# A change to a kernel

A Trainium2 kernel in raw Bass. Each change is traced through the code before it is run; then its result is given, and at the end why.

## The inputs

From the reference program:

~~~python
D_MODEL = 1024
BATCH = 1
SEQ = 1024
DEPTH = 4
DEC_BATCH = 8
DEC_SEQ = 1
PAST_LEN = 1024
PAGE_SIZE = 128
N_MIXERS = 3
N_LAYERS_A = (DEPTH + 2) // 3
N_LAYERS_B = (DEPTH + 1) // 3
N_LAYERS_C = DEPTH // 3
NORM_EPS = 1e-6
LN_EPS = 1e-5
A_EXPAND = 2
D_A = A_EXPAND * D_MODEL
CHUNK = 128
A_GROUPS = 4
HEAD_DIM = 64
N_HEADS = D_MODEL // HEAD_DIM
N_KV_HEADS = N_HEADS // 8
Q_PER_KV = N_HEADS // N_KV_HEADS
WINDOW = 128
ROPE_THETA = 10000.0
D_RNN = D_MODEL
C_BLOCKS = 4
C_BLOCK_W = D_RNN // C_BLOCKS
CONV_W = 4
LRU_C = 8.0
kernel_name = 'hybrid_gmlp_swa_rglru_decode_step'
~~~

The reference program's inputs, by name, type and shape:

~~~text
x_prompt: float32 [1, 1024, 1024]
x_sample: float32 [8, 1, 1024]
cache_b_k: float32 [1, 8, 128, 2, 64]
cache_b_v: float32 [1, 8, 128, 2, 64]
state_c_conv: float32 [1, 8, 3, 1024]
state_c_h: float32 [1, 8, 1024]
norm_pre: float32 [4, 1024]
norm_post: float32 [4, 1024]
a_w_in: float32 [2, 1024, 6144]
a_ln_g: float32 [2, 2048]
a_ln_b: float32 [2, 2048]
a_w_s: float32 [2, 4, 128, 128]
a_b_s: float32 [2, 4, 128]
a_w_out: float32 [2, 2048, 1024]
b_w_in: float32 [1, 1024, 2304]
b_sinks: float32 [1, 16]
b_w_out: float32 [1, 1024, 1024]
c_w_in: float32 [1, 1024, 2048]
c_conv_w: float32 [1, 4, 1024]
c_conv_b: float32 [1, 1024]
c_w_a: float32 [1, 4, 256, 256]
c_b_a: float32 [1, 1024]
c_w_x: float32 [1, 4, 256, 256]
c_b_x: float32 [1, 1024]
c_lam: float32 [1, 1024]
c_w_out: float32 [1, 1024, 1024]
~~~

## The kernel

This version passes the check below. Parts that the changes do not touch are left out, as marked.

~~~python
from contextlib import ExitStack
import numpy as np
import concourse.bass as bass
from concourse import mybir
F32 = mybir.dt.float32
F32R = mybir.dt.float32r
ALU = mybir.AluOpType
ACT = mybir.ActivationFunctionType
AX = mybir.AxisListType
P = 128
D = 1024
KT = D // P
# ... lines 13 to 16 left out
CW = NT // CH
# ... lines 18 to 20 left out
NH, HD, NKV = 16, 64, 2
WIN = 128
NBLK = T // WIN
CONV = 4
NEG = -1e30
W_RING = 3
SCALE = HD ** -0.5
# ... lines 28 to 37 left out
        at = self.unit, self.result
# ... lines 39 to 57 left out
def build(nc, io):
    with ExitStack() as ctx:
# ... lines 60 to 67 left out
        def at(name, offset, shape, dtype=F32):
# ... lines 69 to 90 left out
        ident = keep("ident", [P, P])
# ... lines 92 to 105 left out
        ps = ctx.enter_context(nc.psum_tensor("ps", [P, 8, 512], F32))
# ... lines 107 to 122 left out
        for i, kind in enumerate("abca"):
# ... lines 124 to 168 left out
            if kind == "b":
# ... lines 170 to 184 left out
                L.mask = at(n + "mask", o, [P, 2, 2 * WIN]); o += 4 * WIN * 4
# ... lines 186 to 198 left out
                L.sc = at(n + "sc", sq_at, [P, 2, 4, 2 * WIN])
                L.pt = at(n + "pt", a_at, [P, 2, 2, 4 * P])
                o = H_AT + KT * TILE
                L.kc = at(n + "kc", o, [P, NS, WIN + 1]); o += NS * (WIN + 1) * 4
                L.vc = at(n + "vc", o, [P, NS, P]); o += 4096
                L.qz = at(n + "qz", o, [P, NS, 32]); o += 1024
                L.ss = at(n + "ss", o, [P, 2, WIN + 1]); o += 2 * (WIN + 1) * 4
# ... lines 206 to 264 left out
        def part(c):
            return slice(c * CW, (c + 1) * CW)
# ... lines 267 to 270 left out
        for L in layers:
# ... lines 272 to 289 left out
        def _(sp):
# ... lines 291 to 296 left out
            def x_load(c, g):
                ks = slice(g * KT // X_PARTS[c], (g + 1) * KT // X_PARTS[c])
# ... lines 299 to 330 left out
            for L, prev in zip(layers, [None] + layers):
                while u < L.u1:
# ... lines 333 to 352 left out
                    if L.kind == "b" and u == L.u0 + 5:
                        sp.wait_ge(*L.k_rot.at(1))
                        sp.dma_start(io["kp"], L.kf[:, T - WIN:T]).then_inc(L.kout.sem, 16)
                        sp.dma_start(io["ks"][:, WIN - 1, :], L.kf[:, T:NT]).then_inc(L.kout.sem, 16)
                        sp.dma_start(io["ks"][:, 0:WIN - 1, :], io["kct"][:, 1:WIN, :]).then_inc(L.kout.sem, 16)
                        sp.dma_start(io["vs"][:, 0:WIN - 1, :], io["vct"][:, 1:WIN, :]).then_inc(L.kout.sem, 16)
                    if L.kind == "b" and u == L.u0 + 8:
                        sp.wait_ge(*L.vtok_done.at(2))
                        sp.dma_start(io["vp"], L.vtok[:, NBLK, :]).then_inc(L.kout.sem, 16)
                        sp.dma_start(io["vs"][:, WIN - 1, :], L.v8[0:NS, :]).then_inc(L.kout.sem, 16)
                    u += 1
            for c in range(CH):
                for g in range(2):
                    ks = slice(g * KT // 2, (g + 1) * KT // 2)
# ... lines 367 to 370 left out
        def _(pool):
            def normals(L):
                for i in range(STEPS):
                    pool.wait_ge(*L.Rq.at(i + 1))
                    nc.gpsimd.tensor_tensor(L.sc[:, i % 2], L.sc[:, i % 2],
                                            L.rq[:, i % 2].rearrange("p (h o) -> p h o", o=1).to_broadcast([P, 4, 2 * WIN]),
# ... lines 377 to 385 left out
        def _(pe):
            def product(slot, w, hi, lo, ready=None, free=None, between=None):
                for k in range(KT):
                    if ready is not None:
                        pe.wait_ge(*ready(k))
                    for t, (wt, mv) in enumerate(((w_hi, hi), (w_hi, lo), (w_lo, hi))):
                        for ch in range(CH):
                            mm = nc.tensor.matmul(ps[:, 3 * slot + ch, 0:CW], wt[:, w, k, :],
                                                  mv[:, k, ch * CW:(ch + 1) * CW],
                                                  start=(k == 0 and t == 0), stop=(k == KT - 1 and t == 2))
                    if free is not None:
                        mm.then_inc(free, 1)
                    if between is not None and k < KT - 1:
                        between(k)
                return mm
            def unit(w, slot, u, r, hi, lo, ready=None, free=None, between=None):
# ... lines 402 to 404 left out
                mm = product(slot, w, hi, lo, ready, free, between)
                if free is not None:
                    nc.tensor.drain().then_inc(result, 3)
                else:
                    mm.then_inc(result, 3)
            def piece_of(slot, u, ch, hi, lo):
                for k in range(KT):
                    for t, (wt, mv) in enumerate(((w_hi, hi), (w_hi, lo), (w_lo, hi))):
                        mm = nc.tensor.matmul(ps[:, 3 * slot + ch, 0:CW], wt[:, u % W_RING, k, :], mv[:, k, part(ch)],
                                              start=(k == 0 and t == 0), stop=(k == KT - 1 and t == 2))
                return mm
# ... lines 416 to 448 left out
            def first_pair(L, prev):
                u, r = L.u0, L.r0
                def products(j, k, c):
                    for t, (wt, mv) in enumerate(((w_hi, L.h_hi), (w_lo, L.h_hi), (w_hi, L.h_lo))):
                        if t == 2:
                            pe.wait_ge(*L.h_done.at(KT * c + k + 1))
                        mm = nc.tensor.matmul(ps[:, 3 * j + c, 0:CW], wt[:, (u + j) % W_RING, k, :], mv[:, k, part(c)],
                                              start=(k == 0 and t == 0), stop=(k == KT - 1 and t == 2))
                    return mm
                def square_sum(k, c):
# ... lines 459 to 464 left out
                    mm = nc.tensor.matmul(ps[:, 7 - c % 2, 0:CW], ones[:, :], square_place(c, k), start=(k == 0), stop=(k == KT - 1))
                    mm.then_inc(*((L.ssq_mm.sem, 1) if k == KT - 1 else (L.sq_used.sem, 1)))
                pe.wait_ge(w_lo_done, u + 1)
                for c in range(CH):
# ... lines 469 to 471 left out
                    if c == 0:
                        for k in range(KT):
                            pe.wait_ge(*L.hi_done.at(k + 1))
                            mm = products(0, k, 0)
                            if k == KT - 1:
                                mm.then_inc(result, 1)
                            square_sum(k, 0)
                        pe.wait_ge(w_lo_done, u + 2)
                        for k in range(KT):
                            mm = products(1, k, 0)
                        mm.then_inc(result, 1)
                        if prev is not None:
                            post(prev, 2)
                    else:
                        for k in range(KT):
                            pe.wait_ge(*L.hi_done.at(KT * c + k + 1))
                            for j in range(2):
                                mm = products(j, k, c)
                                if k == KT - 1:
                                    mm.then_inc(result, 1)
# ... lines 492 to 494 left out
            def layer_a(L):
# ... lines 496 to 501 left out
                def turn(m):
                    pe.wait_ge(*L.vst.at(m + 1))
                    pe.wait_ge(*L.y_done.at(m)) if not (m == 0) else pe.wait_ge(*L.stat.at(2 * CH))
                    for b in range(NBLK):
                        mm = nc.tensor.transpose(ps[:, 6 + b // 4, (b % 4) * P:(b % 4 + 1) * P],
                                                 L.vstage[:, b * P:(b + 1) * P], ident[:, :])
                    mm.then_inc(L.vT.sem, 1)
                def mixing(m, g):
                    pe.wait_ge(*L.vt_done.at(m + 1))
                    for b in range(NBLK):
                        mm = nc.tensor.matmul(ps[:, 6 + b // 4, (b % 4) * P:(b % 4 + 1) * P], vt[:, b, :], L.ws[:, g, :],
                                              start=True, stop=True)
                    mm.then_inc(L.mix.sem, 1)
# ... lines 515 to 525 left out
                unit((u + 1) % W_RING, 1, u + 1, r + 1, L.h_hi, L.h_lo, between=sums_between)
                def body(m, g):
                    unit((2 * m + u) % W_RING, 0, 2 * m + u, r + 2 * m, L.h_hi, L.h_lo)
                    turn(m - 1)
                    unit((2 * m + u + 1) % W_RING, 1, 2 * m + u + 1, r + 1 + 2 * m, L.h_hi, L.h_lo,
                         free=L.h_free.sem if m == MA - 1 else None)
                    mixing(m - 1, g)
                pe.wait_ge(*L.ws_done.at(1))
                body(1, 0)
                for g in range(4):
                    for m in range(max(2, 4 * g + 1), min(MA, 4 * g + 5)):
                        body(m, g)
                u, r = u + 2 * MA, r + 2 * MA
                first = L.y_hi, Tiles([(L.y_lo, k) for k in range(KT)])
                unit(u % W_RING, 0, u, r, *first, lambda k: L.y_low.at(k + 1))
                unit((u + 1) % W_RING, 1, u + 1, r + 1, *first)
                turn(MA - 1)
                unit((u + 2) % W_RING, 0, u + 2, r + 2, *first)
                mixing(MA - 1, 3)
                unit((u + 3) % W_RING, 1, u + 3, r + 3, *first)
                later_units(2, KT, u, r, *first)
                u, r = u + KT, r + KT
                second = (Tiles([(L.y_hi_x, k) if k < A_EARLY else (L.y_hi, k) for k in range(KT)]),
                          Tiles([(L.y_lo, KT + k) for k in range(KT)]))
                units(LAST, u, r, *second, lambda k: L.y_low.at(KT + k + 1))
                last_pair(L, *second)
            class Tiles:
                def __init__(self, places):
                    self.places = places
                def __getitem__(self, key):
                    a, k, c_ = key
                    t, m = self.places[k]
                    return t[a, m, c_]
            def layer_b(L):
                u, r = L.u0, L.r0
                pe.wait_ge(*L.vf_done.at(1))
                pe.wait_ge(*L.root.at(CH))
                for b in range(NBLK):
                    mm = nc.tensor.transpose(ps[:, 6 + b // 4, (b % 4) * P:(b % 4 + 1) * P],
                                             L.vf[:, b * P:(b + 1) * P], ident[:, :])
                mm.then_inc(L.v_tr.sem, 1)
                unit((u + 4) % W_RING, 0, u + 4, r + 4, L.h_hi, L.h_lo)
                pe.wait_ge(*L.vtok_done.at(1))
                nc.tensor.transpose(ps[0:NS, 6, 0:P], L.vf[:, T:NT], ident[:, :]).then_inc(L.v_tr.sem, 1)
                unit((u + 5) % W_RING, 1, u + 5, r + 5, L.h_hi, L.h_lo)
                def piece(p):
                    w, ch = u + piece_unit(p), p % 3
                    if ch == 0:
                        pe.wait_ge(w_lo_done, w + 1)
                    if p >= 2:
                        pe.wait_ge(*L.piece_read.at(p - 1))
                    else:
                        pe.wait_ge(evac[0], 3 * ((r + 6) // 2))
                    for k in range(KT):
                        for t, (wt, mv) in enumerate(((w_hi, L.h_hi), (w_hi, L.h_lo), (w_lo, L.h_hi))):
                            mm = nc.tensor.matmul(ps[:, p % 2, 0:CW], wt[:, w % W_RING, k, :], mv[:, k, part(ch)],
                                                  start=(k == 0 and t == 0), stop=(k == KT - 1 and t == 2))
                    mm.then_inc(result, 1)
                def scores(i):
                    qd, n = divmod(i, NBLK)
                    if n == 0:
                        pe.wait_ge(*L.rotated.at(2 * qd + 2))
                    if i == 0:
                        pe.wait_ge(*L.kset.at(1))
                        pe.wait_ge(evac[0], 3 * ((r + 6) // 2))
                        pe.wait_ge(evac[1], 3 * ((r + 6) // 2))
                    else:
                        pe.wait_ge(*L.B.at(i))
                    for t in range(2):
                        for half in range(2):
                            rows = slice(HD * half, HD * half + HD)
                            mm = nc.tensor.matmul(ps[:, 2 + half, t * 2 * WIN:(t + 1) * 2 * WIN],
                                                  L.q[rows, 2 * qd + t, n * WIN:(n + 1) * WIN],
                                                  L.kd[rows, qd // 2, n * WIN:(n + 2) * WIN], start=True, stop=True)
                    mm.then_inc(L.S.sem, 1)
                def turns(i):
                    pe.wait_ge(*L.C.at(i + 1))
                    if i:
                        pe.wait_ge(*L.PC.at(i))
                    for h in range(4):
                        for sb_ in range(2):
                            mm = nc.tensor.transpose(ps[:, 4 + sb_, h * P:(h + 1) * P],
                                                     L.sc[:, i % 2, h, sb_ * WIN:(sb_ + 1) * WIN], ident[:, :])
                    mm.then_inc(L.TP.sem, 1)
                def values(i):
                    qd, n = divmod(i, NBLK)
                    kv = qd // 2
                    pe.wait_ge(*L.PC.at(i + 1))
                    if i >= 2:
                        pe.wait_ge(*L.Dy.at(i - 1))
                    else:
                        pe.wait_ge(*L.vtok_done.at(2))
                    for sb_ in range(2):
                        for half in range(2):
                            mm = nc.tensor.matmul(ps[HD * half:HD * half + HD, 6, (i % 2) * 2 * WIN:(i % 2 + 1) * 2 * WIN],
                                                  L.vtok[:, n + sb_, HD * kv:HD * kv + HD],
                                                  L.pt[:, i % 2, sb_, half * 2 * WIN:(half + 1) * 2 * WIN],
                                                  start=(sb_ == 0), stop=(sb_ == 1))
                    mm.then_inc(L.PV.sem, 1)
                def out_part(j, ch, ks):
                    w, slot = u + 18 + j, j % 2
                    for k in ks:
                        for t, (wt, mv) in enumerate(((w_hi, L.y_hi), (w_hi, L.y_lo), (w_lo, L.y_hi))):
                            mm = nc.tensor.matmul(ps[:, 3 * slot + ch, 0:CW], wt[:, w % W_RING, k, :], mv[:, k, ch * CW:(ch + 1) * CW],
                                                  start=(k == 0 and t == 0), stop=(k == KT - 1 and t == 2))
                    return mm
                def sample_scores():
                    pe.wait_ge(*L.zs.at(1))
                    for b in range(NS):
                        j, g = divmod(b, 4)
                        mm = nc.tensor.matmul(ps[32 * g:32 * g + 32, 7, j * (WIN + 1):(j + 1) * (WIN + 1)],
                                              L.qz[:, b, :], L.kc[:, b, :], start=True, stop=True)
                    mm.then_inc(L.ssS.sem, 1)
                def sample_turns():
                    pe.wait_ge(*L.ssN.at(1))
                    for j in range(2):
                        nc.tensor.transpose(ps[:, 7, j * P:(j + 1) * P], L.ss[:, j, 0:WIN], ident[:, :])
                    nc.tensor.matmul(ps[0:NS, 7, 2 * P:2 * P + NH], L.last[:, :], L.sel[:, 0:NH], start=True, stop=True
                                     ).then_inc(L.ssT.sem, 1)
                def sample_values():
                    pe.wait_ge(*L.ssP.at(1))
                    o = 2 * P + NH
                    nc.tensor.matmul(ps[:, 7, o:o + P], L.v8[0:NS, :], L.zo[0:NS].rearrange("p a b -> p (a b)"),
                                     start=True, stop=False)
                    for b in range(NS):
                        j, g = divmod(b, 4)
                        mm = nc.tensor.matmul(ps[:, 7, o + b * NH:o + (b + 1) * NH], L.vc[:, b, :],
                                              L.pts[:, j, 32 * g:32 * g + NH], start=False, stop=(b == NS - 1))
                    mm.then_inc(L.ssO.sem, 1)
                piece(0)
                scores(0)
                for i in range(STEPS):
                    if i + 1 < STEPS:
                        scores(i + 1)
                    now = list(piece_range(i))
                    for p in now[:1]:
                        piece(p)
                    if i:
                        values(i - 1)
                    for p in now[1:]:
                        piece(p)
                    if i == 25:
                        pe.wait_ge(w_lo_done, u + 19)
                        pe.wait_ge(*L.piece_read.at(36))
                        pe.wait_ge(*L.Lo.at(24))
                        out_part(0, 0, range(0, 6))
                    if i == 26:
                        sample_scores()
                    if i == 27:
                        out_part(0, 1, range(0, 6))
                    if i == 28:
                        sample_turns()
                    if i == 30:
                        sample_values()
                    if i == STEPS - 1:
                        pe.wait_ge(*L.Lo.at(27))
                        out_part(0, 0, range(6, KT))
                    turns(i)
                pe.wait_ge(*L.Lo.at(30))
                out_part(0, 1, range(6, KT))
                values(STEPS - 1)
                pe.wait_ge(w_lo_done, u + 20)
                pe.wait_ge(*L.B.at(STEPS))
# ... lines 689 to 697 left out
            def layer_c(L):
# ... lines 699 to 704 left out
                def gate_unit(n):
# ... lines 706 to 709 left out
                    for q in range(4):
                        slot = (first + q) % 2
                        pe.wait_ge(evac[slot], 3 * ((first + q) // 2))
                        for i in range(2):
                            for t, (wt, mv) in enumerate(((w_hi, L.xc_hi[:, i]), (w_hi, L.xc_lo[i]), (w_lo, L.xc_hi[:, i]))):
                                for ch in range(CH):
                                    mm = nc.tensor.matmul(ps[:, 3 * slot + ch, 0:CW], wt[:, u_ % W_RING, 2 * q + i, :],
                                                          mv[:, ch * CW:(ch + 1) * CW],
                                                          start=(i == 0 and t == 0), stop=(i == 1 and t == 2))
                        mm.then_inc(result, 3)
# ... lines 720 to 736 left out
        def _(act):
            act.dma_start(g_pre[:], io["g_pre"]).then_inc(gains, 16)
            act.dma_start(ident[:, :], io["ident"]).then_inc(consts, 16)
# ... lines 740 to 747 left out
            def cross(prev, L):
# ... lines 749 to 786 left out
                nc.scalar.preload_act_table_set("natural_log_exp_and_others")
# ... lines 788 to 840 left out
            def layer_a(L):
# ... lines 842 to 875 left out
                nc.scalar.preload_act_table_set("natural_log_exp_and_others")
# ... lines 877 to 930 left out
            def layer_b(L):
                def swap(src):
                    for a in range(4):
                        b = a ^ 1
                        rows, other = slice(32 * a, 32 * a + 32), slice(32 * b, 32 * b + 32)
                        act.dma_start(L.sw[rows, :], src(other)).then_inc(L.sw_done.sem, 16)
                act.wait_ge(*L.in_done.at(1))
                swap(lambda rows: L.kf[rows, :])
                def q_swap(j, m):
                    act.wait_ge(*L.in_done.at(j + 1))
                    act.wait_ge(*L.rotated.at(m))
                    swap(lambda rows: L.q[rows, m, :])
# ... lines 943 to 956 left out
                for kv in range(2):
                    for half in range(2):
                        nc.scalar.activation(L.kd[64 * half:64 * half + 64, kv, P:P + NT], L.kf[64 * kv:64 * kv + 64, :], ACT.Copy)
                nc.scalar.drain().then_inc(L.kset.sem, 1)
                q_swap(3, 1)
                w_high(L.u0 + 5)
                for m in range(2):
                    silu(4 + m, m)
                    w_high(L.u0 + 6 + m)
                def exps(i):
                    p = i % 2
                    act.wait_ge(*L.B.at(i + 1))
                    for h in range(4):
                        nc.scalar.activation(L.sc[:, p, h, :], L.sc[:, p, h, :], ACT.Exp, bias=L.mx[:, p, 1, h:h + 1],
                                             accum_out=L.mx[:, p, 2, h:h + 1])
                    nc.scalar.activation(L.mx[:, p, 3, :], L.mx[:, p, 3, :], ACT.Exp)
                    nc.scalar.drain().then_inc(L.X.sem, 1)
                def copies(i):
                    act.wait_ge(*L.TP.at(i + 1))
                    if i >= 2:
                        act.wait_ge(*L.PV.at(i - 1))
                    nc.scalar.activation(L.pt[:, i % 2], ps[:, 4:6, :], ACT.Copy).then_inc(L.PC.sem, 1)
                def highs(i):
                    qd, n = divmod(i, NBLK)
                    cols = slice(n * WIN, (n + 1) * WIN)
                    act.wait_ge(*L.Dy.at(i + 1))
                    nc.scalar.activation(L.y_hi[:, 2 * qd:2 * qd + 2, cols], L.gate[:, 2 * qd:2 * qd + 2, cols], ACT.Copy
                                         ).then_inc(L.Hh.sem, 1)
                exps(0)
                for i in range(STEPS):
                    if i:
                        copies(i - 1)
                    if i + 1 < STEPS:
                        exps(i + 1)
                    if i:
                        highs(i - 1)
                    for j in units_ended(i):
                        unit_end(j)
                    if i == 24:
                        act.wait_ge(result, 3 * (L.r0 + 18))
                        act.dma_start(L.kc[:, :, 0:WIN], io["kcb"]).then_inc(L.at_in.sem, 16)
                        act.dma_start(L.vc[:], io["vct"].rearrange("b s f -> s b f")).then_inc(L.at_in.sem, 16)
                    if i == 27:
                        act.wait_ge(*L.ssE.at(1))
                        nc.scalar.activation(L.ss[:], L.ss[:], ACT.Exp)
                        nc.scalar.activation(L.sm[:, 2], L.sm[:, 2], ACT.Exp)
                        nc.scalar.drain().then_inc(L.ssX.sem, 1)
                copies(STEPS - 1)
                act.wait_ge(*L.ssY.at(1))
                nc.scalar.activation(L.y_hi[:, :, T:NT], L.ys[:], ACT.Copy).then_inc(L.ssH.sem, 1)
                highs(STEPS - 1)
                act.wait_ge(*L.kout.at(16 * 6))
                act.wait_ge(*L.y_lo_done.at(1))
                x_back(L)
                out_single(L, L.r0 + 2 * KT + 2)
            def layer_c(L):
                act.wait_ge(consts, 16 * n_consts)
                nc.scalar.activation(L.sp[:, 0], cvec[:, 7], ACT.Abs)
                nc.scalar.drain()
                nc.scalar.activation(L.sp[:, 0], L.sp[:, 0], ACT.Exp, scale=-1.0).then_inc(L.sp_e.sem, 1)
                def y_high(m):
                    act.wait_ge(*L.y_done.at(m + 1))
                    nc.scalar.activation(L.y_hi[:, m, :], L.it[:, m % 2, :], ACT.Copy).then_inc(L.y_hi_done.sem, 1)
                def square_root(m):
                    nc.scalar.activation(L.rc[m % 2][:], L.rc[m % 2][:], ACT.Sqrt).then_inc(L.root2.sem, 1)
                def silu(m):
                    act.wait_ge(*L.in_done.at(m + 1))
                    nc.scalar.activation(L.gate[:, m, :], L.gate[:, m, :], ACT.Silu).then_inc(L.g_act.sem, 1)
                def conv_high(n):
                    act.wait_ge(*L.conv_done.at(2 * n + 2))
                    for t in range(2):
                        nc.scalar.activation(L.xc_hi[:, t, :], L.xc[:, 2 * n + t, :], ACT.Copy).then_inc(L.xh.sem, 1)
                def gate(m, q, dst, vec):
                    res = L.gate_result(m, q)
                    act.wait_ge(result, 3 * (res + 1))
                    nc.scalar.activation(chunks(dst[:, m % 2, :]), psum_result(res % 2), ACT.Sigmoid, bias=cvec[:, vec, m:m + 1])
                    nc.scalar.drain().then_inc(evac[res % 2], 3)
                for m in range(2, KT):
                    w_high(L.u0 + 2 + m)
                    if m == 4:
                        conv_high(0)
                act.wait_ge(*L.sp_done.at(1))
                def r_gate(m):
                    if m >= 2:
                        act.wait_ge(*L.used.at(m - 1))
                    gate(m, 0, L.rt, 5)
                def i_gate(m):
                    if m >= 2:
                        act.wait_ge(*L.y_lo_done.at(m - 1))
                    gate(m, 1, L.it, 6)
                    nc.scalar.drain().then_inc(L.sig.sem, 1)
                def tanh(m):
                    nc.scalar.activation(L.rc[m % 2][:], L.rt[:, m % 2, :], ACT.Tanh, scale=L.sp[:, 1, m:m + 1])
                def exp(m):
                    nc.scalar.activation(L.rt[:, m % 2, :], L.rt[:, m % 2, :], ACT.Exp, scale=L.sp[:, 2, m:m + 1])
                    nc.scalar.drain().then_inc(L.th.sem, 1)
                def multiplier(m):
                    act.wait_ge(*L.pm.at(m + 1))
                    square_root(m)
                def both(func, m):
                    func(m)
                    func(m + 1)
                for n in range(4):
                    m = 2 * n
                    if n:
                        silu(m - 1)
                    r_gate(m)
                    i_gate(m)
                    if n:
                        w_high(L.u0 + KT + 3 * n + 1)
                    r_gate(m + 1)
                    if n:
                        y_high(m - 1)
                    i_gate(m + 1)
                    w_high(L.u0 + KT + 3 * n + 2)
                    both(tanh, m)
                    both(exp, m)
                    if n < 3:
                        conv_high(n + 1)
                    both(multiplier, m)
                    w_high(L.u0 + KT + 3 * n + 3)
                    silu(m)
                    y_high(m)
                silu(KT - 1)
                y_high(KT - 1)
                w_high(L.u0 + KT + 13)
                out_single(L, L.r0 + KT + 24)
            for L, prev in zip(layers, [None] + layers):
                cross(prev, L)
                (layer_a if L.kind == "a" else layer_b if L.kind == "b" else layer_c)(L)
            cross(layers[-1], None)
        @block.vector
        def _(dve):
            V = nc.vector
            V.memset(zero[:], 0.0)
            V.memset(ones[:], 1.0)
            V.memset(eps[:, 0:1], 1e-6)
            V.memset(eps[:, 1:2], 1e-5)
            V.drain().then_inc(setup, 1)
            dve.wait_ge(gains, 16)
            def w_low(u):
                if u < N_UNITS:
                    dve.wait_ge(w_hi_done, u + 1)
                    V.tensor_tensor(w_lo[:, u % W_RING], w_raw[:, u % W_RING], w_hi[:, u % W_RING], ALU.subtract
                                    ).then_inc(w_lo_done, 1)
            def cross(prev, L):
                def out_add(j, c):
                    dve.wait_ge(result, pair_done(prev.r1 - 2, j, c))
                    acc = prev.acc[:, LAST + j, part(c)]
                    V.tensor_tensor(acc, ps[:, 3 * j + c, 0:CW], acc, ALU.add)
                    V.drain().then_inc(evac[j], 1)
                    V.drain().then_inc(prev.acc_done.sem, 1)
                def out_sum(c):
                    dve.wait_ge(*prev.ysq_done.at(LAST + 2 * c + 1))
                    V.tensor_tensor(ssq[:, part(c)], ssq[:, part(c)], sqt[:, part(c)], ALU.add).then_inc(prev.yssq_done.sem, 1)
                def low(c, k):
                    if L is not None:
                        dve.wait_ge(*L.hi_done.at(KT * c + k + 1))
                        V.scalar_tensor_tensor(L.h_lo[:, k, part(c)], x[:, k, part(c)], g_pre[:, L.i, k:k + 1], L.h_hi[:, k, part(c)],
                                               ALU.mult, ALU.subtract).then_inc(L.h_done.sem, 1)
                def tiles(c, ks):
                    for k in ks:
                        if prev is not None:
# ... lines 1120 to 1133 left out
                            if k:
                                low(c, k - 1)
                            if k == KT - 1:
                                V.drain()
                                low(c, k)
                        else:
                            low(c, k)
# ... lines 1141 to 1145 left out
                if prev is None:
                    w_low(0)
                    tiles(0, range(0, 2))
                    w_low(1)
                    tiles(0, range(2, KT))
                else:
# ... lines 1152 to 1155 left out
                    if L is not None:
                        w_low(L.u0)
# ... lines 1158 to 1169 left out
                    if L is not None:
                        w_low(L.u0 + 1)
# ... lines 1172 to 1175 left out
                if L is not None:
                    first_reads(0)
                    w_low(L.u0 + 2)
                tiles(2, range(KT))
                if L is not None:
                    first_reads(1)
                    first_reads(2)
                    w_low(L.u0 + 3)
# ... lines 1184 to 1193 left out
            def yssq(L):
                for m in range(LAST):
# ... lines 1196 to 1198 left out
                    w_low(L.u1 - KT + m + 2)
            def layer_a(L):
# ... lines 1201 to 1206 left out
                def read_v(m, j):
# ... lines 1208 to 1216 left out
                    if m >= 2:
                        w_low(L.u0 + m + 2)
# ... lines 1219 to 1224 left out
                def read_u(m):
                    read(L.tmp[:, 0, :], 0, 2 * m + (r + 1))
                    V.drain().then_inc(L.in_done.sem, 1)
                    w_low(L.u0 + MA + 2 * m + 2)
                def read_g(m):
                    read(L.tmp[:, 1, :], 1, 2 * m + (r + 2))
                    V.drain().then_inc(L.in_done.sem, 1)
# ... lines 1232 to 1254 left out
                def out_low(first, end):
                    for m in range(first, end):
                        w_low(L.u0 + 3 * MA + m + 2)
# ... lines 1258 to 1265 left out
                read_g(0)
                w_low(L.u0 + MA + 3)
# ... lines 1268 to 1273 left out
                def body(m, g):
# ... lines 1275 to 1281 left out
                    read_g(m)
                    mixed(m - 1, g)
                    w_low(L.u0 + MA + 2 * m + 3)
# ... lines 1285 to 1301 left out
                for m in range(LAST):
# ... lines 1303 to 1309 left out
                    w_low(L.u1 - KT + m + 2)
            def layer_b(L):
# ... lines 1312 to 1330 left out
                for m in range(2):
# ... lines 1332 to 1334 left out
                    w_low(L.u0 + 4 + m)
# ... lines 1336 to 1340 left out
                w_low(L.u0 + 6)
# ... lines 1342 to 1346 left out
                w_low(L.u0 + 7)
                def cols(n):
                    return slice(n * WIN, (n + 1) * WIN)
# ... lines 1350 to 1360 left out
                def maxima(i):
# ... lines 1362 to 1364 left out
                    for h in range(4):
                        half, t = divmod(h, 2)
                        V.tensor_tensor_reduce(L.sc[:, p, h, :], ps[:, 2 + half, t * 2 * WIN:(t + 1) * 2 * WIN],
# ... lines 1368 to 1379 left out
                def outputs(i):
# ... lines 1381 to 1385 left out
                    V.tensor_tensor(g, ps[:, 6, (i % 2) * 2 * WIN:(i % 2 + 1) * 2 * WIN].rearrange("p (t n) -> p t n", t=2), g, ALU.mult
# ... lines 1387 to 1392 left out
                W1 = WIN + 1
                def sample_keys():
                    V.memset(L.qz[:], 0.0)
                    V.drain()
                    for kv in range(2):
                        for half in range(2):
                            V.tensor_copy(L.qz[HD * kv:HD * kv + HD, :, 8 * kv + half:8 * kv + 8:2],
                                          L.q[HD * half:HD * half + HD, 4 * kv:4 * kv + 4, T:NT].rearrange("p t b -> p b t"))
                    dve.wait_ge(*L.at_in.at(16 * 7))
                    for kv in range(2):
                        rows = slice(HD * kv, HD * kv + HD)
                        V.tensor_copy(L.kc[rows, :, WIN], L.kd[rows, kv, P + T:P + NT])
# ... lines 1405 to 1417 left out
                def sample_normals():
# ... lines 1419 to 1428 left out
                    V.tensor_tensor(L.last[:].rearrange("p (j g) -> p j g", j=2),
                                    L.ss[:, :, WIN:W1].to_broadcast([P, 2, 4]),
# ... lines 1431 to 1438 left out
                def sample_outputs():
                    dve.wait_ge(*L.ssO.at(1))
                    o = 2 * P + NH
                    for kv in range(2):
                        src = ps[HD * kv:HD * kv + HD, 7, o:o + P].rearrange("p (b k t r) -> p k r t b", b=NS, k=2, t=4)
                        for half in range(2):
                            rows = slice(HD * half, HD * half + HD)
                            V.tensor_tensor(L.ys[rows, 4 * kv:4 * kv + 4, :], src[:, kv, half], L.gate[rows, 4 * kv:4 * kv + 4, T:NT],
# ... lines 1447 to 1453 left out
                for i in range(STEPS):
# ... lines 1455 to 1467 left out
                    for j in units_ended(i - 1) if i else []:
                        w_low(L.u0 + j + 2)
# ... lines 1470 to 1488 left out
            def layer_c(L):
# ... lines 1490 to 1506 left out
                    V.tensor_tensor(L.sp[:, 4], L.sp[:, 4], L.sp[:, 2], ALU.mult)
                    V.tensor_scalar(L.sp[:, 5], cvec[:, 7], -1.0, 0.0, ALU.mult, ALU.max)
                    V.drain()
                    V.tensor_scalar(L.sp[:, 4], L.sp[:, 4], 16.0, None, ALU.mult)
                    V.drain()
                    V.scalar_tensor_tensor(L.sp[:, 1], L.sp[:, 5], 8.0, L.sp[:, 4], ALU.mult, ALU.add)
                    V.drain()
                    V.tensor_scalar(L.sp[:, 2], L.sp[:, 1], -1.0, None, ALU.mult)
                    V.drain().then_inc(L.sp_done.sem, 1)
                for j in range(2):
                    V.memset(L.xr[j][:, 0:CONV - 1], 0.0)
                V.drain()
                dve.wait_ge(*L.c_in.at(32))
                def tap(t, m):
                    return col_of(cvec, t, m)
                def read_x(m):
                    read(L.xr[m % 2][:, CONV - 1:CONV - 1 + NT], m % 2, m + (r + 1))
                    w_low(L.u0 + 2 + m)
                def conv(m):
                    xr = L.xr[m % 2]
                    st = L.st[:, m]
                    V.tensor_copy(st[:, CONV - 1, :], xr[:, CONV - 1 + T:CONV - 1 + NT])
                    V.tensor_copy(tile_of(L.cp, m), xr[:, T:T + CONV - 1])
                    out = tile_of(L.xc, m)
                    V.tensor_scalar(out[:, 0:T], xr[:, 0:T], tap(0, m), tap(4, m), ALU.mult, ALU.add)
                    V.tensor_scalar(out[:, T:NT], st[:, 0, :], tap(0, m), tap(4, m), ALU.mult, ALU.add)
                    V.drain()
                    for t in range(1, CONV):
                        V.scalar_tensor_tensor(out[:, 0:T], xr[:, t:t + T], tap(t, m), out[:, 0:T], ALU.mult, ALU.add)
                        V.scalar_tensor_tensor(out[:, T:NT], st[:, t, :], tap(t, m), out[:, T:NT], ALU.mult, ALU.add)
                        V.drain()
                    V.drain().then_inc(L.conv_done.sem, 1)
                def decay(m):
                    rt, rc = L.rt[:, m % 2, :], L.rc[m % 2]
                    dve.wait_ge(*L.th.at(m + 1))
                    V.tensor_tensor(L.hs[:], rt, rt, ALU.mult)
                    V.drain()
                    V.scalar_tensor_tensor(rc[:], L.hs[:], 1.0, rc[:], ALU.add, ALU.mult)
                    V.drain().then_inc(L.pm.sem, 1)
                def recur(m):
                    rt, it, rc = L.rt[:, m % 2, :], L.it[:, m % 2, :], L.rc[m % 2]
                    dve.wait_ge(*L.root2.at(m + 1))
                    V.memset(rc[:, 0:1], 1.0)
                    V.drain()
                    dve.wait_ge(*L.ix.at(m + 1))
                    V.tensor_tensor(it, it, rc[:], ALU.mult)
                    V.tensor_tensor(L.hs[:, T:NT], rt[:, T:NT], L.h0[:, m, :], ALU.mult)
                    V.drain()
                    V.tensor_tensor_scan(L.hs[:, 0:T], rt[:, 0:T], it[:, 0:T], 0.0, ALU.mult, ALU.add)
                    V.tensor_tensor(L.hs[:, T:NT], L.hs[:, T:NT], it[:, T:NT], ALU.add)
                    V.drain().then_inc(L.used.sem, 1)
                    V.tensor_copy(L.hp[:, m:m + 1], L.hs[:, T - 1:T])
                    V.tensor_copy(L.hn[:, m, :], L.hs[:, T:NT])
                def gated(m):
                    dve.wait_ge(*L.g_act.at(m + 1))
                    V.tensor_tensor(L.it[:, m % 2, :], L.hs[:], L.gate[:, m, :], ALU.mult)
                    V.drain().then_inc(L.y_done.sem, 1)
                def low(m):
                    dve.wait_ge(*L.y_hi_done.at(m + 1))
                    V.tensor_tensor(L.y_lo[:, m, :], L.it[:, m % 2, :], L.y_hi[:, m, :], ALU.subtract)
                    V.drain().then_inc(L.y_lo_done.sem, 1)
                def conv_low(n):
                    for t in range(2):
                        dve.wait_ge(*L.xh.at(2 * n + t + 1))
                        V.tensor_tensor(L.xc_lo[t][:], L.xc[:, 2 * n + t, :], L.xc_hi[:, t, :], ALU.subtract
                                        ).then_inc(L.xsplit.sem, 1)
                def read_g(m):
                    read(L.gate[:, m, :], m % 2, L.g_result(m) + 1)
                    V.drain().then_inc(L.in_done.sem, 1)
                for m in range(KT):
                    conv(m)
                    if m + 2 < KT:
                        read_x(m + 2)
                    if m == 2:
                        conv_low(0)
                    if m == 4:
                        decay_constants()
                for n in range(4):
                    m = 2 * n
                    if n:
                        read_g(m - 1)
                        gated(m - 1)
                        w_low(L.u0 + KT + 3 * n + 1)
                        low(m - 1)
                    w_low(L.u0 + KT + 3 * n + 2)
                    decay(m)
                    decay(m + 1)
                    if n < 3:
                        conv_low(n + 1)
                    read_g(m)
                    recur(m)
                    gated(m)
                    w_low(L.u0 + KT + 3 * n + 3)
                    recur(m + 1)
                    low(m)
                read_g(KT - 1)
                gated(KT - 1)
                low(KT - 1)
                w_low(L.u0 + KT + 13)
                yssq(L)
            for L, prev in zip(layers, [None] + layers):
                cross(prev, L)
                (layer_a if L.kind == "a" else layer_b if L.kind == "b" else layer_c)(L)
            cross(layers[-1], None)
INS = {
    "xt": (KT, P, NT), "wu": (N_UNITS, P, 8 * P), "ident": (P, P), "tri": (P, P),
    "g_pre": (P, 4, KT), "g_post": (P, 4, KT), "ln_g": (P, 2, MA), "ln_b": (P, 2, MA), "cvec": (P, 8, KT),
    "wst": (2, P, 4, P), "bs": (2, 4, P), "corner": (2, 4),
    "cos": (P, NT), "sin": (P, NT), "sink": (1, NH), "sink_s": (P, 2), "sel": (P, NH + 4), "mask": (P, 2, 2 * WIN), "dx": (NS, NS, NH),
    "kct": (P, WIN, NS), "kcb": (P, NS, WIN), "vct": (NS, WIN, P),
    "st": (P, KT, CONV - 1, NS), "h0": (P, KT, NS),
}
OUTS = {
    "y": (KT, P, NT), "av": (2, P, MA, NS), "kp": (P, WIN), "vp": (WIN, P), "ks": (P, WIN, NS), "vs": (NS, WIN, P),
    "ccp": (P, KT, CONV - 1), "chp": (P, KT), "ccs": (P, KT, CONV - 1, NS), "chs": (P, KT, NS),
}
def shape_constants():
    row = np.arange(P)
    half = HD // 2
    inv = np.float32(10000.0) ** (-np.arange(half, dtype=np.float32) / np.float32(half))
    pos = np.concatenate([np.arange(T), np.full(NS, 1024)]).astype(np.float32)
    angle = (pos[None, :] * inv[row % half][:, None]).astype(np.float32)
    sign = np.where(row % HD < half, -1.0, 1.0).astype(np.float32)[:, None]
    q, s = np.arange(WIN)[:, None], np.arange(2 * WIN)[None, :]
    seen = (s - WIN <= q) & (q - (s - WIN) <= WIN)
    mask = np.stack([np.where(seen & (s >= WIN), 0.0, NEG), np.where(seen, 0.0, NEG)], axis=1)
    return {
        "ident": np.eye(P, dtype=np.float32),
        "tri": (row[:, None] <= row[None, :]).astype(np.float32),
        "cos": np.cos(angle), "sin": np.sin(angle) * sign,
        "mask": mask.astype(np.float32),
        "dx": np.repeat(np.eye(NS, dtype=np.float32)[:, :, None], NH, axis=2),
        "sel": np.concatenate([row[:, None] % 32 == np.arange(NH)[None], row[:, None] // 32 == np.arange(4)[None]], axis=1
                              ).astype(np.float32),
    }
def by_units(w):
    return w.reshape(8, P, -1, P).transpose(2, 1, 0, 3).reshape(-1, P, 8 * P)
def by_features(v):
    return np.moveaxis(v.reshape(v.shape[:-1] + (-1, P)), -1, 0)
def lay_out(i):
    units = []
    for j, kind in ((0, "a"), (0, "b"), (0, "c"), (1, "a")):
        if kind == "a":
            w = by_units(i["a_w_in"][j])
            u, v, g = w[:MA], w[MA:2 * MA], w[2 * MA:]
            units += [v, np.stack([u, g], axis=1).reshape(-1, P, 8 * P)]
            units += [by_units(i["a_w_out"][j][:D]), by_units(i["a_w_out"][j][D:])]
        elif kind == "b":
            w = by_units(i["b_w_in"][0])
            q, g = w[:KT].reshape(4, 2, P, 8 * P), w[KT + 2:].reshape(4, 2, P, 8 * P)
            units += [w[KT:KT + 2], np.stack([q, g], axis=1).reshape(-1, P, 8 * P), by_units(i["b_w_out"][0])]
        else:
            w = by_units(i["c_w_in"][0])
            ax = np.stack([i["c_w_a"][0], i["c_w_x"][0]]).reshape(2, 4, 2, P, 2, P)
            gates = ax.transpose(1, 3, 4, 0, 2, 5).reshape(4, 1, P, 8 * P)
            g = w[KT:].reshape(4, 2, P, 8 * P)
            units += [w[:KT], np.concatenate([gates, g], axis=1).reshape(-1, P, 8 * P)]
            units.append(by_units(i["c_w_out"][0]))
    xall = np.concatenate([i["x_prompt"][0], i["x_sample"][:, 0]], axis=0)
    kct = i["cache_b_k"][0].transpose(2, 3, 0, 1)
    cvec = np.concatenate([i["c_conv_w"][0], i["c_conv_b"], i["c_b_a"], i["c_b_x"], i["c_lam"]], axis=0)
    sinks = i["b_sinks"][0]
    sink_s = np.tile(np.concatenate([sinks, np.zeros(NH, np.float32)])[:, None], (4, 2))
    return {
        "xt": xall.T.reshape(KT, P, NT),
        "wu": np.concatenate(units, axis=0),
        "g_pre": by_features(i["norm_pre"]), "g_post": by_features(i["norm_post"]),
        "ln_g": by_features(i["a_ln_g"]), "ln_b": by_features(i["a_ln_b"]), "cvec": by_features(cvec),
        "wst": i["a_w_s"].transpose(0, 3, 1, 2), "bs": i["a_b_s"], "corner": i["a_w_s"][:, :, 0, 0],
        "sink": sinks.reshape(4, 2, 2).transpose(0, 2, 1).reshape(1, NH), "sink_s": sink_s,
        "kct": kct.transpose(0, 1, 3, 2).reshape(P, WIN, NS),
        "kcb": kct.reshape(P, NS, WIN),
        "vct": i["cache_b_v"][0].reshape(NS, WIN, P),
        "st": by_features(i["state_c_conv"][0]).transpose(0, 3, 2, 1),
        "h0": by_features(i["state_c_h"][0]).transpose(0, 2, 1),
        **shape_constants(),
    }
def kernel(**inputs):
# ... lines 1685 to 1700 left out
    def heads(a):
        return a.reshape(a.shape[:-1] + (NKV, HD))
# ... lines 1703 to 1715 left out
~~~

## The check

Each version is built for the chip and then run in the instruction-level simulator with its race detector on. The run must end, and the outputs must be finite and agree with the reference within bounds. A version can fail by a data race, a semaphore race, a deadlock, NaN or inf, wrong values, a read of memory that it has not written, or a refusal by the build. The simulator fills memory that was never written with NaN and refuses most reads of bytes that still belong to an earlier tile.

## Change 1, to the kernel above

~~~diff
--- before.py
+++ after.py
@@ -603,9 +603,12 @@
                     if i:
                         pe.wait_ge(*L.PC.at(i))
                     for h in range(4):
-                        for sb_ in range(2):
-                            mm = nc.tensor.transpose(ps[:, 4 + sb_, h * P:(h + 1) * P],
-                                                     L.sc[:, i % 2, h, sb_ * WIN:(sb_ + 1) * WIN], ident[:, :])
+                        for turned in range(2):
+                            for sb_ in range(2):
+                                o = HD * (turned ^ sb_)
+                                rows = slice(o, o + HD)
+                                mm = nc.tensor.transpose(ps[:, 4 + sb_, h * P + o:h * P + o + HD],
+                                                         L.sc[rows, i % 2, h, sb_ * WIN:(sb_ + 1) * WIN], ident[rows, rows])
                     mm.then_inc(L.TP.sem, 1)
                 def values(i):
                     qd, n = divmod(i, NBLK)
~~~

### Trace

1. The diff has one hunk, inside `turns(i)` of `layer_b`, on the PE.
   - Old code: per `h`, two transposes of `L.sc[:, i % 2, h, ...]` (128 rows) into bank `4 + sb_`, columns `h * P` to `h * P + 128`, with the full `ident`.
   - New code: per `h`, four transposes of 64 rows each, picked by `o = HD * (turned ^ sb_)`, into columns `h*P+o` to `h*P+o+64` of bank `4 + sb_`, with `ident[rows, rows]`.
   - The waits on `L.C` and `L.PC` and the `mm.then_inc(L.TP.sem, 1)` stay; `mm` is now the sixteenth transpose instead of the eighth.

2. Shapes. With HD = 64, the input is 64 partitions by 128 columns, the identity block is 64 by 64, and the output is 128 partitions by 64 columns. For `out = in.T @ identity`, [128, 64] is right. `ident[64:128, 64:128]` is an identity block and starts at the same partition as `L.sc[64:128, ...]`, so both operands name one row tile. Row starts are 0 and 64, both allowed tile positions. Output starts at partition 0 and stays in one 2 KiB bank: the largest column is 3*128+64+64 = 512.

3. Coverage by hand.
   - h=0, turned=0: sb_=0 has o=0, bank 4 columns 0-63; sb_=1 has o=64, bank 5 columns 64-127.
   - h=0, turned=1: sb_=0 has o=64, bank 4 columns 64-127; sb_=1 has o=0, bank 5 columns 0-63.
   - h=2 gives the same at columns 256-383, and h=3 ends at bank 5 columns 384-447 from rows 0-63.
   
   Every one of the 512 columns of both banks is written once, and query row r lands in column h*128+r as before. The values match the old layout, which `copies` reads as `ps[:, 4:6, :]`.

4. Do the `has_written` bits matter with more writes to a bank? Nothing accumulates in banks 4 and 5 here, and the Trainium skill's PSUM page says only bits are cleared, never data. The four packed transposes per bank become eight on disjoint columns. No stale sum arises.

5. Does one increment on the last transpose cover the others, now that two row tiles are busy? The penultimate one is rows 64-127 into bank 4; the last is rows 0-63 into bank 5. The Trainium skill's TensorE page states that matmuls complete in program order across tiles and that a single increment on the last is sound. `L.TP` still rises by one per step, so `act.wait_ge(*L.TP.at(i + 1))` keeps its count for i = 0, 15 and 31.

6. Cross-engine order. Input: `pe.wait_ge(*L.C.at(i + 1))` precedes all reads of `L.sc`. Output: `pe.wait_ge(*L.PC.at(i))` holds writes until ACT has copied step i-1. At i = 0 there is no `PC` wait, but `scores(0)` has already waited on `evac[1]`, which covers slot 1, banks 3 to 5. No new cross-engine overlap appears.

7. Are two row tiles writing one bank with something between them? Number the transposes of h=0: T1 rows 0 to bank 4; T2 rows 64 to bank 5; T3 rows 64 to bank 4; T4 rows 0 to bank 5. T1 and T3 share bank 4 and all four quadrants, from disjoint row tiles; T2 and T4 do the same in bank 5. The Trainium skill's PSUM page says that different row tiles cannot access one bank at the same time and that software must synchronise them, with a collision or wrong sums as the result. There is no wait between T1 and T4.

8. Does the XOR order close this? It makes the neighbours T1/T2 and T3/T4 use different banks. T3 queues behind T2 on its own row tile, and T2 starts just after T1, so equal lengths suggest that T1's writes precede T3's. That is a timing argument: T2 uses other rows than T1, so T3 depends on T2 and not on T1. T3 to the next T1 of h=1 (rows 0, bank 4) repeats the pattern. By contrast, `scores` puts each row half in its own bank with `ps[:, 2 + half, ...]`, so it never relies on such timing.

9. Weighing. Shapes, values, counts and cross-engine waits hold. The one exposed place is banks 4 and 5, each written from row tiles 0 and 64 with no ordering beyond queue order. A detector that orders by row tile should report a PSUM bank conflict at the first `turns(0)`; one that goes by modelled times may accept the alternation. The forecast is a data race, with a pass a real possibility.

Verdict before the run: it fails with a data race (chance of passing: 42 in 100).

### Result

The version failed with a data race.

~~~text
PsumBankConflict: PSUM bank conflict (core 0): PE WRITE(ps) and the earlier PE WRITE(ps) both use PSUM bank 4, partitions 0-31, and nothing orders them: the earlier instruction is PE instruction #5422 and engine PE is only synchronized with PE instructions through #5393. PSUM collision: two Tensor Engine matmuls from different row tiles (stationary operands at SBUF partitions 0 and 64, tiling mode 64x128) write the same PSUM bank quadrant (partitions 0-127 and 0-127) without ordering. The PE array runs different row tiles of one tiling mode concurrently; on trn2 this is NRT error 1004 (PSUM_COLLISION) at 4 or more fp32 columns per matmul and silently wrong sums at 1-2 columns.
Prior Instruction I-6565 :  PE Matmult wait:S[C]>=1 out=[dt.float32@ps_set+2048:[[4096, 128], [1, 64]]] in=[dt.float32@ident_57_set:[[128, 64], [1, 64]], dt.float32@l1_sc_113_set:[[2048, 64], [1, 128]]] start_tensor_calc=True stop_tensor_calc=True is_transpose=True tile_size=(64, 128) tile_position=(0, 0) 
Current Instruction I-6567 :  PE Matmult out=[dt.float32@ps_set+2112:[[4096, 128], [1, 64]]] in=[dt.float32@ident_57_set+8256:[[128, 64], [1, 64]], dt.float32@l1_sc_113_set+131072:[[2048, 64], [1, 128]]] start_tensor_calc=True stop_tensor_calc=True is_transpose=True tile_size=(64, 128) tile_position=(64, 0) 
~~~

## Trying a fix

Step 7 found it: prior I-6565 is T1, row tile 0, bank 4 from column 0 (`ps_set+2048`); current I-6567 is T3, row tile 64, column 64 (`ps_set+2112`). Each row half needs its own bank, as in `scores`, with `copies` restoring the layout of `L.pt`.

~~~diff
--- before.py
+++ after.py
@@ -604,9 +604,9 @@
                         pe.wait_ge(*L.PC.at(i))
                     for h in range(4):
-                        for turned in range(2):
-                            for sb_ in range(2):
-                                o = HD * (turned ^ sb_)
-                                rows = slice(o, o + HD)
-                                mm = nc.tensor.transpose(ps[:, 4 + sb_, h * P + o:h * P + o + HD],
+                        for sb_ in range(2):
+                            for half in range(2):
+                                rows = slice(HD * half, HD * half + HD)
+                                o = (4 * sb_ + h) * HD
+                                mm = nc.tensor.transpose(ps[:, 4 + half, o:o + HD],
                                                          L.sc[rows, i % 2, h, sb_ * WIN:(sb_ + 1) * WIN], ident[rows, rows])
                     mm.then_inc(L.TP.sem, 1)
@@ -979,5 +979,6 @@
                     if i >= 2:
                         act.wait_ge(*L.PV.at(i - 1))
-                    nc.scalar.activation(L.pt[:, i % 2], ps[:, 4:6, :], ACT.Copy).then_inc(L.PC.sem, 1)
+                    nc.scalar.activation(L.pt[:, i % 2].rearrange("p s c -> p (s c)").rearrange("p (g u r) -> p g u r", u=2, r=HD),
+                                         ps[:, 4:6, :].rearrange("p u (g r) -> p g u r", r=HD), ACT.Copy).then_inc(L.PC.sem, 1)
                 def highs(i):
                     qd, n = divmod(i, NBLK)
~~~

Rows 0-63 now reach only bank 4 and rows 64-127 only bank 5, while the row tiles still alternate. Group `g = 4 * sb_ + h` ends at column 512, and the copy puts it at `g * P + HD * half` in `L.pt`, where `values` reads it. The semaphore counts stay. The new risk is the copy's three free dimensions and the chained rearrange; a pass is likely. Chance of passing: 87 in 100.

The patched version passed the check.

The run confirms that separate banks for the two row halves satisfy the detector and that the outputs still agree with the reference; it was not run on a chip. The patch cures the fault without a new wait. The 64-row transposes stay. The row tiles now alternate at every transpose, where the change issued them as 0, 64, 64, 0 for each `h`; the `turned ^ sb_` order and the bank layout per `sb_` are given up. The two hunks were run only together.

## Why change 1 failed

The rule is in the Trainium skill's PSUM page: different row tiles may not access one PSUM bank at the same time, and software must order them. Before the change each transpose took all 128 rows of `L.sc` as one row tile, so queue order was enough. A chip is exposed too: the page reports error 1004 at four or more fp32 columns for such writes that collide, and here each has 64. Whether this pair would overlap there is not run.

The trace in hindsight. The forecast was right. Step 7 decided it, with T1 and T3 as the reported pair. Step 8 left open whether alternating banks orders the pair; the result settles that the detector does not count it as order. Step 9's "one that goes by modelled times may accept the alternation" was a guess about the checker, now closed. Step 6 speaks of cross-engine order only, and stands. Step 8's contrast with `scores`, one bank per row half within a step, holds, and the patched version passes with that placement in `turns`.

To carry over. When a TensorE instruction is split by contraction rows, list the start partition and PSUM bank of each piece: two pieces of one tiling mode on different row tiles writing one bank and quadrant need a wait or an explicit drain between them or a bank each, and alternating banks in issue order is no substitute.
